# A change to a kernel

A Trainium2 kernel in raw Bass. Each change is traced through the code before it is run; then its result is given, and at the end why.

## The inputs

From the reference program:

~~~python
D_MODEL = 1024
BATCH = 1
SEQ = 512
DEPTH = 1
N_MEM = 256
CONV_CH = D_MODEL
CONV_WIDTH = 31
N_HEADS = 8
HEAD_DIM = D_MODEL // N_HEADS
ATTN_W = N_HEADS * HEAD_DIM
IDX_HEADS = 8
IDX_DIM = 64
TOPK_MAX = 256
Q_BLOCK = 128
X_HEADS = 4
X_HEAD_DIM = 128
X_W = X_HEADS * X_HEAD_DIM
D_FF = 4 * D_MODEL
EPS = 1e-6
IN_SIZES = (CONV_CH, CONV_CH, ATTN_W, ATTN_W, ATTN_W, IDX_HEADS * IDX_DIM, IDX_DIM, IDX_HEADS, D_MODEL, D_MODEL)
IN_WIDTH = sum(IN_SIZES)
ML_HEADS = 4
ML_QK = 64
ML_V = 128
ML_CONV = 4
ML_CHUNK = 64
MLA_HEADS = 8
MLA_NOPE = 64
MLA_ROPE = 32
MLA_V = 64
MLA_Q_RANK = 256
MLA_KV_RANK = 128
ROPE_THETA = 10000.0
D_FF_2 = 4 * D_MODEL
ML_WIDTH = ML_HEADS * ML_V
MLA_WIDTH = MLA_HEADS * MLA_V
MIX_WIDTH = ML_WIDTH + MLA_WIDTH
QK_COLS = 2 * ML_HEADS * ML_QK
GATE_COLS = 2 * ML_HEADS
IN_WIDTH_2 = QK_COLS + 2 * ML_WIDTH + GATE_COLS + MLA_Q_RANK + MLA_KV_RANK + MLA_ROPE
_drawn_inputs = setup_inputs
def setup_inputs(seed=0):
    out = dict(first_inputs(seed))
    for name, value in second_inputs(seed + 1).items():
        if name != "x":
            out[name + "_2"] = value
    return out
def setup_inputs(seed=0):
    import zlib
    import numpy as np
    out = dict(_drawn_inputs(seed))
    spreads = {}
    factors = {'norm_mix_g': 3.359,
     'b_gate': 8.0,
     'conv_ln_g': 5.128,
     'conv_ln_b': 5.342,
     'norm_x_g': 8.0,
     'norm_mem_g': 8.0,
     'conv_b_2': 15.195,
     'q_norm_2': 7.379,
     'kv_norm_2': 2.695,
     'norm_ffn_g': 4.187,
     'ml_head_norm_2': 7.511}
    for name, (base, spread) in spreads.items():
        noise = np.random.default_rng([zlib.crc32(name.encode()), seed]).standard_normal(out[name].shape)
        drawn = base * np.exp(spread * noise) if base else spread * noise
        out[name] = jnp.asarray(drawn.astype(out[name].dtype))
    for name, factor in factors.items():
        out[name] = (out[name] * factor).astype(out[name].dtype)
    return out
~~~

## The kernel

This version passes the check below. Parts that the changes do not touch are left out, as marked.

~~~python
from contextlib import ExitStack
import numpy as np
import concourse.bass as bass
from concourse import mybir
ALU = mybir.AluOpType
ACT = mybir.ActivationFunctionType
AX = mybir.AxisListType
F32 = mybir.dt.float32
F32R = mybir.dt.float32r
I32 = mybir.dt.int32
P = 128
D = 1024
KB = D // P
T = 512
# ... lines 15 to 20 left out
HEADS = 8
# ... lines 22 to 24 left out
XH = 4
ML_HEADS = 4
ML_QK = 64
ML_V = 128
ML_TAPS = 4
MLA_HEADS = 8
NOPE = 64
ROPE = 32
MLA_V = 64
FF_GROUPS = 4
RING = 4
# ... lines 36 to 41 left out
STAGES = [("MK", 4), ("MV", 4), ("QI", 4), ("KI", 1), ("C", 16), ("G", 16), ("V", 8), ("ATT", 16),
          ("CO", 8), ("AO", 8), ("MX", 8), ("QX", 4), ("OX", 4), ("FF1", 64), ("CQ", 2), ("CKV", 1),
          ("KR", 1), ("QK", 4), ("UQ", 2), ("UKV", 1), ("OA", 1), ("VM", 4), ("OM", 3), ("WO", 8), ("FF2", 64)]
CH = {}
_n = 0
for _name, _count in STAGES:
    CH[_name] = _n
    _n += _count
CHUNKS = _n
OUTS = [("MK", 4), ("MV", 2), ("QI", 4), ("KI", 1), ("C", 16), ("G", 16), ("V", 8), ("ATT", 16),
        ("CO", 8), ("AO", 8), ("MX", 8), ("QX", 4), ("OX", 8), ("FF1", 64), ("CQ", 2), ("CKV", 1),
        ("KR", 1), ("QK", 4), ("UQ", 8), ("UKV", 8), ("OA", 1), ("VM", 4), ("OM", 3), ("WO", 8), ("FF2", 64)]
# ... lines 54 to 70 left out
CONSTS = [("ident", P), ("ones", P), ("bias", T), ("maskT", P), ("misc", 8)]
CON = {}
_n = 0
for _name, _count in CONSTS:
    CON[_name] = _n
    _n += _count
NCONST = _n
EPS_COL, INV_COL, SIGN_COL, ONE_COL = 0, 1, 2, 3
TWO_PI = float(2 * np.pi)
PI_SAFE = float(np.nextafter(np.float32(np.pi), np.float32(0)))
PI_HI = 6.28125
PI_MID = float(np.float32(np.floor((TWO_PI - PI_HI) * 2.0 ** 21) / 2.0 ** 21))
PI_LO = float(np.float32(TWO_PI - PI_HI - PI_MID))
ROUND = 12582912.0
SEMAPHORES = """
angles centred cn_hi_done cn_ready cn_scaled conv_done convact_ready cq_squared f_hi f_ready f_sq
floors_done gains_ready gate_step gated gates_done gates_turned gcols_done hg_hi hg_ready ki_split
kr_moved kv_keys_done kv_odd kv_values_done late_landed ln_added ln_hi ln_inv ln_root ln_scaled ln_silu ln_squared
# ... lines 89 to 95 stand in the diff
uq_out vm_rows wi_copied wi_turned x2_done x2_gained y_pool y_scaled y_written rows_done
"""
CO_BESIDE = 3
ML_EVERY, ML_START = 7, 3
ML_END = ML_EVERY * (ML_HEADS - 1) + ML_START + 13
BESIDE = [3, 3, 2, 4, 4, 4, 4, 3, 3, 2, 0, 2, 2, 2, 1, 1, 2, 1, 2, 1, 1, 1, 2, 1, 2, 1, 1, 1]
BESIDE_DONE = {2: 0, 4: 1, 6: 2, 9: 3, 15: 4, 21: 5, 27: 6}
BESIDE_BANK = 7
CONV_AT = {0: 0, 1: 2, 5: 1, 8: 3}
SILU_AT = {4: (0, 2), 10: (1, 3)}
KEYS_AT = {0: (1,), 4: (2, 3), 8: (4, 5), 10: (6, 7)}
GATES_AT = 1
LN_MEAN_AT, LN_VAR_AT, LN_SCALE_AT, LN_SILU_AT, LN_SPLIT_AT = 4, 9, 12, 16, 17
MEM_SCALE_AT = 26
def program(nc, stream, xT, memT, cols_in, consts_in, pos_in, out):
    with ExitStack() as ctx:
        def sem(name):
            return ctx.enter_context(nc.semaphore(name))
        def at(name, shape, offset, dt=F32):
            return nc.alloc_sbuf_tensor_at(name, shape, dt, offset=offset)
        W0, A0, B0, C0 = 2048, 34816, 67584, 101376
        G0, H0, QK0, BIAS0, KX0, TMP0, CON0 = 134144, 166912, 183296, 191488, 199680, 207872, 220160
# ... lines 118 to 128 left out
        gate_c = at("gate_c", [P, KB, T], G0)
        gate_a = at("gate_a", [P, KB, T], G0 + 16384)
# ... lines 131 to 153 left out
        gcols = at("gcols", [P, 2, TB, ML_HEADS], small0 + 2528)
        fcols = at("fcols", [P, TB, ML_HEADS], small0 + 2656)
# ... lines 156 to 158 left out
        mem_raw = at("mem_raw", [P, KB, M], G0)
        mem_sq = at("mem_sq", [P, KB, M], G0 + 8192)
        mem_hi = at("mem_hi", [P, KB, M], G0 + 16384, F32R)
        mem_lo = at("mem_lo", [P, KB, M], G0 + 24576, F32R)
# ... lines 163 to 170 left out
        ln_rstd = at("ln_rstd", [P, T], small0 + 480)
        ln_sq = at("ln_sq", [P, KB, T], B0)
        qxT = at("qxT", [P, XH, T], G0)
        xo_hi = at("xo_hi", [P, XH, T], C0, F32R)
        xo_lo = at("xo_lo", [P, XH, T], C0 + 16384, F32R)
        ff_t = at("ff_t", [P, 2, T], TMP0)
        ff_f = at("ff_f", [P, 2, T], TMP0 + 4096)
        ssq_g = at("ssq_g", [P, T], TMP0 + 8192)
        sq_g = at("sq_g", [P, T], TMP0 + 10240)
        cq_sq = at("cq_sq", [P, 3, T], TMP0)
        cq_rstd = at("cq_rstd", [P, 2, T], TMP0 + 6144)
        cq = at("cq", [P, 3, T], C0)
        cn_hi = at("cn_hi", [P, 3, T], TMP0, F32R)
        cn_lo = at("cn_lo", [P, 3, T], C0 + 24576, F32R)
# ... lines 185 to 190 stand in the diff
        kh = at("kh", [P, MLA_HEADS, T], C0)
        gt = at("gt", [P, 6, T], B0)
        ropet = at("ropet", [P, 2, T], G0 + 24640)
        angle = at("angle", [P, 2, T], G0)
        rot = at("rot", [P, 2, T], B0 + 22528)
        krT = at("krT", [P, T], B0 + 26624)
        posi = at("posi", [P, T], G0 + 4096, I32)
        qrot = at("qrot", [P, 2, T], B0 + 28672)
        sT = at("sT", [P, 2, T], TMP0)
        decay = at("decay", [P, 2, T], B0 + 12288)
        negm_diag = at("negm_diag", [P, TB, P], B0 + 16384)
        mrow = at("mrow", [P, T], B0 + 18432)
        ml_square = at("ml_square", [P, T], B0 + 20480)
        ml_spread = at("ml_spread", [P, TB, P], C0 + 24576)
# ... lines 205 to 207 left out
        for k, hi, lo in ((4, B0 + 28672, B0 + 30720), (0, B0 + 2048, B0 + 4096), (5, C0 + 26624, C0 + 28672),
                          (6, C0 + 30720, B0 + 10240), (1, G0 + 28736, B0 + 26624)):
# ... lines 210 to 213 left out
        y_out = at("y_out", [P, KB, T], G0)
# ... lines 215 to 218 left out
        ident = con("ident", P)
# ... lines 220 to 225 left out
        w_lo_done = sem("w_lo_done")
# ... lines 227 to 234 left out
        sems = {n: sem(n) for n in SEMAPHORES.split()}
# ... lines 236 to 238 left out
        DSA_G, X_G, MLA_G = 0, HEADS, HEADS + XH
        def keys_of(G, qb):
            return M if X_G <= G < MLA_G else (qb + 1) * P
        def scale_of(G):
            if G < MLA_G:
                return float(P) ** -0.5
            return float(NOPE + ROPE) ** -0.5
        def bias_of(G, qb):
# ... lines 247 to 249 left out
            if G < X_G or G >= MLA_G:
                return con("bias", n, T - n)
            return con("bias", n, 0)
        def out_of(G):
            if G < X_G:
                return ps[2][:, :], c_hi[:, G, :], c_lo[:, G, :]
            if G < MLA_G:
                return ps[2][:, :], xo_hi[:, G - X_G, :], xo_lo[:, G - X_G, :]
            h = G - MLA_G
            r = slice(MLA_V * (h % 2), MLA_V * (h % 2) + MLA_V)
            return ps[2][r, :], mix_hi[ML_HEADS + h // 2][r, :], mix_lo[ML_HEADS + h // 2][r, :]
        def turned_bank(U):
            return ps[6 + U % 2] if U < 4 * MLA_G else ps[6]
# ... lines 263 to 265 left out
        def _(sp):
# ... lines 267 to 271 left out
            with sp.Fori(1, CHUNKS // RING) as i:
# ... lines 273 to 275 left out
                                 stream[bass.ds(RING * i + j, 1), :, :].rearrange("o p n -> (o p) n")
                                 ).then_inc(raw_landed[j], 16)
            for i in range(KB):
                if i in POOL_ADDS:
                    sp.wait_ge(sems["y_pool"], POOL_ADDS.index(i) + 1)
                else:
                    sp.wait_ge(sems["y_written"], len([j for j in range(i + 1) if j not in POOL_ADDS]))
                sp.dma_start(out[:, i, :], y_out[:, i, :]).then_inc(out_landed, 16)
            sp.wait_ge(out_landed, 16 * KB)
        @block.gpsimd
        def _(pool):
            nc.gpsimd.memset(conv_in[:, :, 0:PAD], 0.0).then_inc(sems["pad_zeroed"], 1)
            def remainder(c, j):
                pool.wait_ge(w_hi_done, c + 1)
                nc.gpsimd.tensor_tensor(w_lo[:, j, :], w_raw[:, j, :], w_hi[:, j, :].bitcast(F32),
# ... lines 291 to 299 stand in the diff
            for j in range(KB):
                nc.gpsimd.tensor_tensor(res[:, j, :], res[:, j, :], col("norm_final_g", j).to_broadcast([P, T]),
                                        ALU.mult).then_inc(sems["x2_gained"], 1)
            for j in range(KB):
                pool.wait_ge(sems["x2_gained"], j + 1)
                nc.gpsimd.tensor_tensor(res[:, j, :], res[:, j, :], rstd[:, :], ALU.mult).then_inc(sems["x2_done"], 1)
            def ml_lo(h):
                pool.wait_ge(sems["ml_hi"], h + 1)
                if h == 1:
                    pool.wait_ge(sems["rope_done"], MLA_HEADS)
                nc.gpsimd.tensor_tensor(mix_lo[h], hml[:, h % 2, :], mix_hi[h].bitcast(F32), ALU.subtract
                                        ).then_inc(sems["ml_ready"], 1)
            for c in range(CH["OM"], CH["WO"] + 1):
                remainder(c, c % RING)
            for h in range(ML_HEADS):
                ml_lo(h)
                if h < RING - 1:
                    remainder(CH["WO"] + 1 + h, 1 + h)
            with pool.Fori(mix + 1, last) as i:
                for j in range(RING):
                    remainder(RING * i + j, j)
            for j in range(AHEAD):
                remainder(CH["FF2"] + j, j)
            for j in range(1, KB):
                pool.wait_ge(sems["post_scaled"], j + 1)
                pool.wait_ge(sems["x2_done"], KB)
                nc.gpsimd.tensor_tensor(res[:, j, :], res[:, j, :], mixed[:, j, :], ALU.add
                                        ).then_inc(sems["post_added"], 1)
            remainder(CH["FF2"] + AHEAD, AHEAD)
            with pool.Fori(last + 1, CHUNKS // RING) as i:
                for j in range(RING):
                    remainder(RING * i + j, j)
# ... lines 332 to 336 left out
        def _(pe):
            def mm(o, l, r, start=True, stop=True):
                return nc.tensor.matmul(o, l, r, start=start, stop=stop)
            def three(o, wh, wl, xh, xl, start, stop):
                mm(o, wh, xh, start, False)
                mm(o, wh, xl, False, False)
                return mm(o, wl, xh, False, stop)
# ... lines 344 to 348 left out
            def chunk(c, slot, o, bank, hi, lo, width=T, ready=None, base=0, first=None, ks=range(KB)):
                if ks[0] == 0:
                    pe.wait_ge(w_lo_done, c + 1)
# ... lines 352 to 360 left out
            def stage(name, n, hi, lo, width=T, ready=None, base=0):
# ... lines 362 to 367 left out
                with pe.Fori(0, n // RING) as i:
# ... lines 369 to 371 left out
            def token_major(c0, o0, blocks, hi, lo, ready=None, base=0, beside=None):
                for t in range(RING):
# ... lines 374 to 376 left out
                    pe.wait_ge(w_lo_done, c0 + t + 1)
                    for b in range(blocks):
                        if t == 0:
                            bank_free(o0 + b)
                        for kk in range(2):
# ... lines 382 to 387 left out
                            mm(o, xh, wh, k == 0, False)
                            mm(o, xh, wl, False, False)
                            m = mm(o, xl, wh, False, k == KB - 1)
# ... lines 391 to 393 left out
            def stat(n, bank, parts, width=T):
                for k, (s, v, part) in enumerate(parts):
                    if s is not None:
                        pe.wait_ge(s, v)
                    m = mm(ps[bank][:, 0:width], ones, part, k == 0, k == len(parts) - 1)
                m.then_inc(sems["stat_ready"], 1)
            def token_scales(squares, src, n, part=None, last=None):
                if part in (None, 0):
# ... lines 402 to 404 left out
                    for tb in range(TB):
                        b = slice(tb * P, (tb + 1) * P)
                        m = mm(ps[STAT][:, tb:tb + 1], src[:, b], ones[:, 0:1], True, last is None)
                        if last is not None:
                            m = mm(ps[STAT][:, tb:tb + 1], last[1][:, b], ones[:, 0:1], False, True)
                    m.then_inc(sems["stat_ready"], 1)
                if part in (None, 1):
                    pe.wait_ge(sems["spread_done"], n)
                    for tb in range(TB):
                        m = mm(ps[5][:, tb * P:(tb + 1) * P], ones, spread[:, tb, :])
                    m.then_inc(sems["scales_ready"], 1)
            def attend(G0, n_heads, score, value, hook=None):
                n_units = 4 * n_heads
                def scores(n):
                    U, G, qb = 4 * G0 + n, G0 + n // 4, n % 4
                    if U >= 2:
                        pe.wait_ge(sems["p_ready"], U - 1)
                    score(G, qb, ps[4 + U % 2][:, 0:keys_of(G, qb)]).then_inc(sems["s_ready"], 1)
                def turn(n):
                    U, G, qb = 4 * G0 + n, G0 + n // 4, n % 4
                    pe.wait_ge(sems["p_scaled"], U + 1)
                    if U >= 2:
                        pe.wait_ge(sems["pT_copied"], U - 1 if U < 4 * MLA_G else U)
                    for kb in range(keys_of(G, qb) // P):
                        r = slice(kb * P, (kb + 1) * P)
                        m = nc.tensor.transpose(turned_bank(U)[:, r], probs[:, U % 2, r], ident)
                    m.then_inc(sems["pT_ready"], 1)
                def values_out(n):
                    U, G, qb = 4 * G0 + n, G0 + n // 4, n % 4
# ... lines 434 to 437 left out
                    for kb in range(nk):
                        m = mm(out_of(G)[0][:, qb * P:(qb + 1) * P], value(G, kb),
                               probsT[:, U % 2, kb * P:(kb + 1) * P], kb == 0, kb == nk - 1)
                    m.then_inc(sems["pv_done"], 1)
# ... lines 442 to 458 left out
            pe.wait_ge(sems["qi_split"], 2)
            stage("KI", 1, a_hi, a_lo)
            pe.wait_ge(sems["mem_added"], 3)
            mm(ps[4][:, 0:M], ones, mem_sq[:, 0, :])
            for b in range(MB):
                m = mm(ps[4][:, M + b:M + b + 1], mem_sq[:, 0, b * P:(b + 1) * P], ones[:, 0:1])
# ... lines 465 to 467 left out
            for tb in range(TB):
                m = nc.tensor.transpose(ps[5][:, tb * IDX_HEADS:(tb + 1) * IDX_HEADS],
                                        wi_rows[0:IDX_HEADS, tb * P:(tb + 1) * P],
                                        ident[0:IDX_HEADS, 0:IDX_HEADS])
            m.then_inc(sems["wi_turned"], 1)
            for n in range(3 * IDX_HEADS):
                qb, h = 1 + n // IDX_HEADS, n % IDX_HEADS
                r = slice(IDX_DIM * (h % 2), IDX_DIM * (h % 2) + IDX_DIM)
                if n >= 2:
                    pe.wait_ge(sems["relu_ready"], n - 1)
                o, keys, b = ps[6 + n % 2][:, 0:(qb + 1) * P], slice(0, (qb + 1) * P), slice(qb * P, (qb + 1) * P)
                if n == 0:
                    pe.wait_ge(sems["qi_split"], IDX_HEADS)
                    pe.wait_ge(sems["ki_split"], 2)
                mm(o, qi_parts[:, h, b], ki_hi[:, keys], True, False)
                mm(o, qi_parts[r, h, b], ki_lo[r, keys], False, True).then_inc(sems["logits_ready"], 1)
# ... lines 484 to 499 left out
            def dsa_score(G, qb, o):
                pe.wait_ge(evac_act, O["ATT"] + 2 * G + 2)
                return mm(o, qT[:, G % 2, qb * P:(qb + 1) * P], kT[:, G % 2, 0:(qb + 1) * P])
            def dsa_hook(n):
# ... lines 504 to 510 left out
                if n in (LN_MEAN_AT, LN_VAR_AT):
                    pe.wait_ge(sems["ln_added"], (KB - 1) * (1 if n == LN_MEAN_AT else 2))
                    mm(ps[3][:, :], ones, ln_rstd[:, :]).then_inc(sems["ln_sum"], 1)
# ... lines 514 to 537 left out
            def x_score(G, qb, o):
# ... lines 539 to 542 left out
                return mm(o, qxT[:, h, qb * P:(qb + 1) * P], kxT[:, h, :])
            attend(X_G, XH, x_score, lambda G, kb: vx[:, kb, (G - X_G) * P:(G - X_G + 1) * P], x_hook)
            for j in range(XH):
                c = CH["OX"] + j
                pe.wait_ge(w_lo_done, c + 1)
# ... lines 548 to 559 left out
            def feed_forward(name, s, hset, norm):
# ... lines 561 to 570 left out
                with pe.Fori(1, FF_GROUPS) as g:
# ... lines 572 to 577 left out
            stage("CQ", 2, a_hi, a_lo, ready=sems["hg_ready"], base=2 * KB)
# ... lines 579 to 583 left out
            for tb in range(TB):
                m = nc.tensor.transpose(ps[6][:, tb * P:(tb + 1) * P], ssq[:, tb * P:(tb + 1) * P], ident)
# ... lines 586 to 592 left out
            for t in range(2):
                c = CH["UQ"] + t
                pe.wait_ge(w_lo_done, c + 1)
                for j in range(4):
                    o = O["UQ"] + 4 * t + j
                    bank_free(o)
                    for k in range(2):
                        if t == 0 and j == 0:
                            pe.wait_ge(sems["cn_ready"], k + 1)
# ... lines 602 to 608 left out
            pe.wait_ge(w_lo_done, c + 1)
            pe.wait_ge(sems["cn_ready"], 3)
# ... lines 611 to 623 left out
            chunk(CH["OA"], CH["OA"] % RING, O["OA"], O["OA"] % RING, a_hi, a_lo)
            def turn_gates():
                pe.wait_ge(evac_dve, O["VM"] - DVE_FROM)
                pe.wait_ge(sems["gates_done"], 1)
                for tb in range(TB):
                    for i, row in enumerate((0, 3)):
                        c = (i * TB + tb) * ML_HEADS
                        m = nc.tensor.transpose(ps[3][:, c:c + ML_HEADS], gt[0:ML_HEADS, row, tb * P:(tb + 1) * P],
                                                ident[0:ML_HEADS, 0:ML_HEADS])
                m.then_inc(sems["gates_turned"], 1)
            def values_step(tb, k):
                c, o = CH["VM"] + k // 2, O["VM"] + tb
                if tb == 0 and k % 2 == 0:
                    pe.wait_ge(w_lo_done, c + 1)
# ... lines 638 to 642 left out
                mm(bank, xh, wh, k == 0, False)
                mm(bank, xh, wl, False, False)
                m = mm(bank, xl, wh, False, k == KB - 1)
                if tb == TB - 1 and k % 2 == 1:
                    m.then_inc(chunk_done, 1)
                elif k == KB - 1:
                    m.then_inc(sems["vm_rows"], 1)
            def gate_step(j, k):
                c, o = CH["OM"] + j, O["OM"] + j
                if k == 0:
                    pe.wait_ge(evac_dve, o - DVE_FROM)
                chunk(c, c % RING, None, BESIDE_BANK, a_hi, a_lo, ks=range(k, k + 1))
            def beside(n):
                for u in range(sum(BESIDE[:n]), sum(BESIDE[:n + 1])):
                    if u < TB * KB:
                        values_step(u // KB, u % KB)
                    else:
                        gate_step(u // KB - TB, u % KB)
            pe.wait_ge(evac_dve, O["OA"] - DVE_FROM)
# ... lines 662 to 684 stand in the diff
                    pe.wait_ge(sems["ml_sT"], u + 1)
                    if h == 0:
                        pe.wait_ge(evac_dve, O["VM"] + jb + 1 - DVE_FROM)
                    if jb == 0 and h >= 1:
                        pe.wait_ge(sems["ml_num"], h)
                        pe.wait_ge(sems["ml_gated"], h)
                    part = sT[:, u % 2, 0:T - jb * P]
                    mm(num[:, jb * P:T], v_ml[:, jb, h * ML_V:(h + 1) * ML_V], part, jb == 0, jb == TB - 1)
                    for qb in range(jb, TB):
                        m = mm(dn[:, qb:qb + 1], part[:, (qb - jb) * P:(qb - jb + 1) * P], ones[:, 0:1],
                               jb == 0 and qb == 0, jb == TB - 1)
                    m.then_inc(sems["ml_out"], 1)
                if st == 8:
                    pe.wait_ge(sems["ml_sq"], h + 1)
                    pe.wait_ge(sems["ml_den"], h + 1)
                    for tb in range(TB):
                        m = mm(dn[:, TB + tb:TB + tb + 1], ml_square[:, tb * P:(tb + 1) * P], ones[:, 0:1])
                    m.then_inc(sems["ml_sum"], 1)
                if st == 10:
                    pe.wait_ge(sems["ml_spread"], h + 1)
                    for tb in range(TB):
                        m = mm(dn[:, tb * P:(tb + 1) * P], ones, ml_spread[:, tb, :])
                    m.then_inc(sems["ml_scale"], 1)
            def ml_hook(n):
                if n == GATES_AT:
                    turn_gates()
                beside(n)
                for h in range(ML_HEADS):
                    ml_step(h, n - ML_START - ML_EVERY * h)
            def mla_score(G, qb, o):
                h = G - MLA_G
# ... lines 716 to 722 stand in the diff
            def wo_step(j, i):
                c, o, k = CH["WO"] + j, O["WO"] + j, order[i]
                if i == 0:
                    pe.wait_ge(w_lo_done, c + 1)
                    if j == 0:
                        pe.wait_ge(evac_dve, O["WO"] - DVE_FROM)
                    elif j == 1:
                        pe.wait_ge(sems["pT_copied"], 4 * (MLA_G + MLA_HEADS))
                    else:
                        bank_free(o)
                if j == 0 and k < ML_HEADS:
                    pe.wait_ge(sems["ml_ready"], k + 1)
                elif j == 0:
                    pe.wait_ge(sems["o_ready"], MLA_G + 2 * (k - ML_HEADS) + 2)
# ... lines 737 to 749 left out
            def norm_pre_mlp(k):
                pe.wait_ge(sems["res_sq"], 4 * KB + k + 1)
                mm(ps[STAT][:, :], ones, sq[:, k % 2, :], k == 0, k == KB - 1).then_inc(sems["post_summed"], 1)
# ... lines 753 to 756 left out
        def _(act):
# ... lines 758 to 775 left out
            def empty(c, o, dst, rows=slice(0, P), width=T, row_block=None):
# ... lines 777 to 781 left out
            def attend(G0, n_heads, hook=None, after=None):
                n_units = 4 * n_heads
                def exps(n):
                    U, G, qb = 4 * G0 + n, G0 + n // 4, n % 4
# ... lines 786 to 788 left out
                    r = slice(0, keys_of(G, qb))
                    A.activation(probs[:, U % 2, r], ps[4 + U % 2][:, r], ACT.Exp, bias=negmax[:, U % 2:U % 2 + 1],
                                 scale=-1.0, accum_out=rowsum[:, U % 2:U % 2 + 1]).then_inc(sems["p_ready"], 1)
                def turned(n):
                    U, G, qb = 4 * G0 + n, G0 + n // 4, n % 4
                    act.wait_ge(sems["pT_ready"], U + 1)
                    if U >= 2:
                        act.wait_ge(sems["pv_done"], U - 1)
                    r = slice(0, keys_of(G, qb))
                    A.copy(probsT[:, U % 2, r], turned_bank(U)[:, r]).then_inc(sems["pT_copied"], 1)
                def out_hi(G):
                    o, hi, _ = out_of(G)
                    act.wait_ge(sems["pv_done"], 4 * (G + 1))
                    if G == MLA_G + MLA_HEADS - 2:
# ... lines 803 to 806 left out
                for n in range(n_units):
# ... lines 808 to 812 left out
                    if n % 4 == 0 and n >= 4:
                        out_hi(G0 + n // 4 - 1)
                    if after is not None:
                        after(n)
                out_hi(G0 + n_heads - 1)
# ... lines 818 to 846 left out
            low, high = slice(0, IDX_DIM), slice(IDX_DIM, 2 * IDX_DIM)
# ... lines 848 to 895 left out
            def dsa_hook(n):
# ... lines 897 to 911 left out
                if n == LN_SILU_AT:
                    for k in range(KB):
                        act.wait_ge(sems["ln_scaled"], k + 1)
                        A.activation(conv_io[:, k, :], conv_io[:, k, :], ACT.Silu, bias=col("conv_ln_b", k)
# ... lines 916 to 923 left out
            act.wait_ge(sems["pv_done"], 4 * X_G)
# ... lines 925 to 931 left out
            def residual(e, hset, i, gain, dst_hi, done, src=None, gain_g=None):
# ... lines 933 to 936 left out
                if e == 4 and i >= 2:
                    act.wait_ge(sems["post_summed"], i - 1)
                elif e == 5 and i < 2:
                    act.wait_ge(sems["post_summed"], KB - 1 + i)
# ... lines 941 to 983 left out
            def feed_forward(name, s, last, beside=None):
                ff_group(name, s, 0, beside=beside)
                with act.Fori(1, FF_GROUPS - 1) as g:
# ... lines 987 to 989 left out
            act.wait_ge(sems["pv_done"], 4 * MLA_G)
            act.dma_start(posi[:, :], pos_in.to_broadcast([P, T])).then_inc(sems["late_landed"], 16)
            rr = slice(NOPE, NOPE + ROPE)
# ... lines 993 to 1000 left out
            round_to(CH["CQ"])
            root(4, rstd[:, :], STAT, 1.0 / D)
            round_to(CH["CQ"] + 1)
# ... lines 1004 to 1006 left out
            for i in range(3):
                act.wait_ge(evac_dve, O["CQ"] + i + 1 - DVE_FROM)
                A.activation(cq_sq[:, i, :], cq[:, i, :], ACT.Square).then_inc(sems["cq_squared"], 1)
                round_to(CH["CQ"] + 1 + i)
            act.wait_ge(evac_dve, O["KR"] + 1 - DVE_FROM)
            g4 = slice(0, ML_HEADS)
            A.activation(gt[g4, 0, :], krT[g4, :], ACT.Identity, bias=col("b_gates_2", 0, p1=ML_HEADS)
                         ).then_inc(sems["gate_step"], 1)
            A.copy(gt[g4, 1, :], krT[32:32 + ML_HEADS, :]).then_inc(sems["gate_step"], 1)
            act.wait_ge(sems["gate_step"], 2)
            A.activation(gt[g4, 2, :], gt[g4, 1, :], ACT.Abs, bias=col("b_gates_2", 1, p1=ML_HEADS)
                         ).then_inc(sems["gate_step"], 1)
            act.wait_ge(sems["gate_step"], 3)
            A.activation(gt[g4, 2, :], gt[g4, 2, :], ACT.Exp, scale=-1.0).then_inc(sems["gate_step"], 1)
            act.wait_ge(sems["gate_step"], 4)
            A.activation(gt[g4, 2, :], gt[g4, 2, :], ACT.Ln, bias=con("misc", 1, ONE_COL, p1=ML_HEADS)
                         ).then_inc(sems["gate_step"], 1)
            A.copy(rot[NOPE:NOPE + ROPE, 1, :], krT[96:128, :]).then_inc(sems["kr_moved"], 1)
# ... lines 1025 to 1033 left out
            def open_gate(j):
                act.wait_ge(evac_dve, (O["OA"] if j == 0 else O["OM"] + j - 1) + 1 - DVE_FROM)
                A.activation(ogate[:, j, :], ogate[:, j, :], ACT.Sigmoid).then_inc(sems["o_gated"], 1)
            for t in range(2):
                c, o = CH["UQ"] + t, O["UQ"] + 4 * t
                round_to(c)
                act.wait_ge(sems["uq_out"], 3 * t + 3)
                A.copy(qh[0:NOPE, 4 * t + 1, :], ps[(o + 2) % RING][NOPE:2 * NOPE, :]).then_inc(sems["q_moved"], 1)
                act.wait_ge(chunk_done, c + 1)
                A.copy(qh[0:NOPE, 4 * t + 3, :], ps[(o + 3) % RING][NOPE:2 * NOPE, :]).then_inc(sems["q_moved"], 1)
                act.wait_ge(sems["rope_q"], t + 1)
                if t == 1:
                    for j in range(4):
                        act.wait_ge(sems["kv_keys_done"], j + 1)
                        A.copy(kh[0:NOPE, 2 * j + 1, :], ps[(O["UKV"] + j) % RING][NOPE:2 * NOPE, :]
                               ).then_inc(sems["kv_odd"], 1)
                for i in range(4):
                    A.copy(qh[rr, 4 * t + i, :], qrot[ROPE * i:ROPE * (i + 1), t, :]).then_inc(sems["q_roped"], 1)
            round_to(CH["UKV"])
            round_to(CH["OA"])
            open_gate(0)
            round_to(CH["VM"])
            def ml_step(h, st):
# ... lines 1057 to 1061 left out
                if 2 <= st < 2 + TB:
                    jb = st - 2
                    u = 4 * h + jb
# ... lines 1065 to 1067 left out
                    g = gcols[:, 0, jb, h:h + 1]
                    m = A.activation(decay[:, u % 2, 0:P], negm_diag[:, jb, :], ACT.Exp, bias=g)
                    if jb < TB - 1:
                        m = A.activation(decay[:, u % 2, P:T - jb * P], mrow[:, (jb + 1) * P:T], ACT.Exp,
# ... lines 1072 to 1079 left out
                    act.wait_ge(sems["ml_var"], h + 1)
                    A.activation(mcol[:, 3, :], mcol[:, 2, :], ACT.Sqrt).then_inc(sems["ml_root"], 1)
                if st == 11:
                    act.wait_ge(sems["ml_gated"], h + 1)
                    if h == 2:
                        act.wait_ge(chunk_done, CH["WO"])
                    A.copy(mix_hi[h], hml[:, h % 2, :]).then_inc(sems["ml_hi"], 1)
            cast_at = {9: CH["VM"] + 2, 10: CH["VM"] + 3, 11: CH["OM"], 16: CH["OM"] + 1, 22: CH["OM"] + 2, 28: CH["WO"]}
            def ml_hook(n):
                if n == GATES_AT + 1:
                    act.wait_ge(sems["gcols_done"], 1)
                    A.activation(fcols[:, :, :], gcols[:, 1, :, :], ACT.Exp, scale=-1.0).then_inc(sems["floors_done"], 1)
                if n in cast_at:
                    round_to(cast_at[n])
                for h in range(ML_HEADS):
# ... lines 1095 to 1101 stand in the diff
            for n in range(4 * MLA_HEADS, ML_END):
                ml_hook(n)
            for j in range(KB):
                round_to(CH["WO"] + j)
                if j < KB - 1:
                    residual(3, None, j, None, None, (evac_dve, O["WO"] + j + 1 - DVE_FROM), src=mixed)
                else:
                    act.wait_ge(chunk_done, CH["WO"] + j + 1)
                    act.wait_ge(sems["ssq_added"], 4 * KB - 2)
                    A.activation(sq[:, j % 2, :], ps[(O["WO"] + j) % RING][:, :], ACT.Square).then_inc(sems["res_sq"], 1)
            root(8, ncol[:, :], STAT, 1.0 / D, TB)
            for j in range(KB):
                residual(4, 3, j, col("norm_pre_mlp_2", j), a_hi,
                         (sems["post_added"], j) if j else (sems["post_first"], 1))
            root(9, rstd[:, :], STAT, 1.0 / D, sums=(sems["post_summed"], KB))
# ... lines 1117 to 1120 left out
        def _(dve):
# ... lines 1122 to 1128 left out
            def spread_columns(c, dst, done):
                for tb in range(TB):
                    m = V.tensor_scalar(dst[:, tb, :], ident, c[:, tb:tb + 1], None, ALU.mult)
# ... lines 1132 to 1140 left out
            def attend(G0, n_heads, hook=None):
                n_units = 4 * n_heads
                def mask(n):
                    U, G, qb = 4 * G0 + n, G0 + n // 4, n % 4
                    b = U % 2
                    dve.wait_ge(sems["s_ready"], U + 1)
                    if U >= 2:
                        dve.wait_ge(sems["p_ready"], U - 1)
                    r = slice(0, keys_of(G, qb))
# ... lines 1150 to 1152 left out
                def normalise(n):
                    U, G, qb = 4 * G0 + n, G0 + n // 4, n % 4
                    b = U % 2
                    dve.wait_ge(sems["p_ready"], U + 1)
# ... lines 1157 to 1159 left out
                    V.tensor_scalar(p, p, rowinv[:, b:b + 1], None, ALU.mult).then_inc(sems["p_scaled"], 1)
                mask(0)
                mask(1)
                for n in range(n_units):
# ... lines 1164 to 1168 left out
                    if n % 4 == 0 and n >= 4:
                        out_lo(G0 + n // 4 - 1)
                out_lo(G0 + n_heads - 1)
# ... lines 1172 to 1195 left out
            low, high = slice(0, IDX_DIM), slice(IDX_DIM, 2 * IDX_DIM)
            def split_indexer(j):
                dve.wait_ge(evac_act, O["QI"] + j + 1)
                bank = ps_of(O["QI"] + j)
                for n, (own, other) in enumerate(((low, high), (high, low))):
                    if j < 4:
                        V.tensor_tensor(qi_parts[other, 2 * j + n, :], bank[own, :],
                                        qi_parts[own, 2 * j + n, :].bitcast(F32), ALU.subtract
                                        ).then_inc(sems["qi_split"], 1)
# ... lines 1205 to 1210 left out
            for n, half in enumerate((4, 2, 1)):
# ... lines 1212 to 1251 left out
            dve.wait_ge(sems["pad_zeroed"], 1)
            dve.wait_ge(sems["stat_root"], 2)
            with dve.Fori(0, KB // 2) as r:
# ... lines 1255 to 1260 left out
                for k in range(TAPS):
                    for e in range(2):
# ... lines 1263 to 1265 left out
                        if k == 0:
# ... lines 1267 to 1269 left out
                            continue
# ... lines 1271 to 1409 left out
            def feed_forward(name, s, dst, last, beside=None):
                ff_group(name, s, 0, dst, beside=beside)
                with dve.Fori(1, FF_GROUPS - 1) as g:
# ... lines 1413 to 1423 left out
            rr = slice(NOPE, NOPE + ROPE)
# ... lines 1425 to 1429 left out
            def rotary(j):
# ... lines 1431 to 1434 left out
                if KB < j < KB + 3:
# ... lines 1436 to 1440 left out
                    for i, part in enumerate((PI_HI, PI_MID, PI_LO)):
# ... lines 1442 to 1462 left out
            for i in range(2):
                dve.wait_ge(chunk_done, CH["CQ"] + i + 1)
                V.tensor_tensor(cq[:, i, :], ps_of(O["CQ"] + i), rt[:, :], ALU.mult).then_inc(evac_dve, 1)
# ... lines 1466 to 1471 left out
            V.memset(qk_in[:, :, 0:ML_TAPS - 1], 0.0).then_inc(sems["qk_pad"], 1)
            dve.wait_ge(sems["qk_pad"], 1)
# ... lines 1474 to 1477 left out
            taps = [0]
            def qk_conv(j):
                dve.wait_ge(evac_dve, O["QK"] + j + 1 - DVE_FROM)
                for k in range(ML_TAPS):
                    x, w = qk_in[:, j, k:k + T], col("conv_w_2", j * ML_TAPS + k)
                    if k == 0:
                        V.tensor_scalar(qk_ml[:, j, :], x, w, col("conv_b_2", j), ALU.mult, ALU.add
                                        ).then_inc(sems["ml_conv"], 1)
                    else:
                        dve.wait_ge(sems["ml_conv"], taps[0])
                        V.scalar_tensor_tensor(out=qk_ml[:, j, :], in0=x, scalar=w, in1=qk_ml[:, j, :],
                                               op0=ALU.mult, op1=ALU.add).then_inc(sems["ml_conv"], 1)
                    taps[0] += 1
            qk_out(0)
            inverse(6, cq_rstd[:, 0, :])
            inverse(7, cq_rstd[:, 1, :])
            qk_out(1)
            for i in range(3):
                g = col("q_norm_2", i) if i < 2 else col("kv_norm_2")
                V.scalar_tensor_tensor(out=cq[:, i, :], in0=cq[:, i, :], scalar=g, in1=cq_rstd[:, i // 2, :],
                                       op0=ALU.mult, op1=ALU.mult).then_inc(sems["cn_scaled"], 1)
            qk_out(2)
            g4 = slice(0, ML_HEADS)
            steps = [0]
            def chained(ins):
                ins.then_inc(sems["row_step"], 1)
# ... lines 1504 to 1509 stand in the diff
                                ).then_inc(sems["cn_ready"], 1)
            dve.wait_ge(sems["kr_moved"], 1)
            dve.wait_ge(sems["rope_step"], 15)
            chained(V.tensor_tensor(rot[rr, 0, :], krT[rr, :], cosT[rr, :], ALU.mult))
            chained(V.tensor_tensor(rot[rr, 1, :], rot[rr, 1, :], sinT[rr, :], ALU.mult))
            chained(V.tensor_tensor(krT[rr, :], rot[rr, 0, :], rot[rr, 1, :], ALU.add))
            qk_out(3)
            dve.wait_ge(sems["gate_step"], 5)
            chained(V.tensor_scalar(gt[g4, 1, :], gt[g4, 1, :], col("b_gates_2", 1, p1=ML_HEADS), 0.0,
                                    ALU.add, ALU.min))
            chained(V.tensor_tensor(gt[g4, 1, :], gt[g4, 1, :], gt[g4, 2, :], ALU.subtract))
            chained(V.tensor_tensor_scan(gt[g4, 3, :], gt[g4, 1, :], gt[g4, 5, :], 0.0, ALU.add, ALU.add))
            for t in range(2):
                o = O["UQ"] + 4 * t
                for i, table in enumerate((cosT, sinT)):
# ... lines 1525 to 1530 left out
                for i in range(2):
                    dve.wait_ge(sems["q_moved"], 2 * t + i + 1)
                    V.tensor_copy(qh[0:NOPE, 4 * t + 2 * i, :], ps_of(o + 2 + i)[0:NOPE, :]).then_inc(evac_dve, 1)
            V.tensor_copy(kh[rr, 0, :], krT[rr, :]).then_inc(sems["rope_done"], 1)
            for j in range(4):
                dve.wait_ge(sems["kv_odd"], j + 1)
                V.tensor_copy(kh[0:NOPE, 2 * j, :], ps_of(O["UKV"] + j)[0:NOPE, :]).then_inc(evac_dve, 1)
# ... lines 1538 to 1543 left out
            chained(V.tensor_tensor(gt[g4, 0, :], gt[g4, 0, :], gt[g4, 3, :], ALU.subtract))
            chained(V.tensor_tensor_scan(gt[g4, 4, :], gt[g4, 5, :], gt[g4, 0, :], 0.0, ALU.add, ALU.max))
            V.tensor_tensor(gt[g4, 3, :], gt[g4, 3, :], gt[g4, 4, :], ALU.add).then_inc(sems["gates_done"], 1)
            def gate_out(j, bank):
                V.tensor_tensor(ogate[:, j, :], bank, rt[:, :], ALU.mult).then_inc(evac_dve, 1)
            dve.wait_ge(chunk_done, CH["OA"] + 1)
            gate_out(0, ps_of(O["OA"]))
# ... lines 1551 to 1562 left out
            def ml_step(h, st):
# ... lines 1564 to 1572 left out
                if 3 <= st < 3 + TB:
                    jb = st - 3
                    u = 4 * h + jb
                    dve.wait_ge(sems["ml_s"], u + 1)
# ... lines 1577 to 1579 left out
                    w = slice(0, T - jb * P)
                    V.scalar_tensor_tensor(out=sT[:, u % 2, w], in0=ps[3][:, w], scalar=float(ML_QK) ** -0.5,
                                           in1=decay[:, u % 2, w], op0=ALU.mult, op1=ALU.mult
                                           ).then_inc(sems["ml_sT"], 1)
                if st == 7:
                    dve.wait_ge(sems["ml_out"], 4 * (h + 1))
                    dve.wait_ge(sems["floors_done"], 1)
                    for i, sign in enumerate((-1.0, 1.0)):
# ... lines 1588 to 1602 left out
                    V.scalar_tensor_tensor(out=mcol[:, 2, :], in0=ps[1][:, TB:2 * TB], scalar=1.0 / ML_V,
                                           in1=mcol[:, 1, :], op0=ALU.mult, op1=ALU.add).then_inc(sems["ml_var"], 1)
                if st == 9:
                    dve.wait_ge(sems["ml_root"], h + 1)
                    V.reciprocal(mcol[:, 3, :], mcol[:, 3, :]).then_inc(sems["ml_inv"], 1)
                    dve.wait_ge(sems["ml_inv"], h + 1)
                    spread_columns(mcol[:, 3, :], ml_spread, sems["ml_spread"])
                if st == 10:
                    dve.wait_ge(sems["ml_scale"], h + 1)
                    dve.wait_ge(sems["ml_num"], h + 1)
                    V.tensor_tensor(hm, hm, ps[1][:, :], ALU.mult).then_inc(sems["ml_gated"], 1)
            def ml_hook(n):
                for h in range(ML_HEADS):
                    ml_step(h, n - ML_START - ML_EVERY * h)
                for h in KEYS_AT.get(n, ()):
# ... lines 1618 to 1623 stand in the diff
                                  ps[3][:, 0:2 * TB * ML_HEADS].rearrange("p (i t h) -> p i t h", i=2, t=TB)
                                  ).then_inc(sems["gcols_done"], 1)
                if n in BESIDE_DONE:
                    beside_out(BESIDE_DONE[n])
            attend(MLA_G, MLA_HEADS, ml_hook)
            for n in range(4 * MLA_HEADS, ML_END):
                ml_hook(n)
            for j in range(KB):
                dve.wait_ge(chunk_done, CH["WO"] + j + 1)
                if j == KB - 1:
                    dve.wait_ge(sems["res_sq"], 4 * KB)
                V.tensor_copy(mixed[:, j, :], wo_bank(j)[:, :]).then_inc(evac_dve, 1)
                add_square(3, j)
            token_scales(8, 2)
            for j in range(KB):
                V.scalar_tensor_tensor(out=mixed[:, j, :], in0=mixed[:, j, :], scalar=col("norm_post_mix_2", j),
                                       in1=ps[5][:, :], op0=ALU.mult, op1=ALU.mult).then_inc(sems["post_scaled"], 1)
                if j == 0:
                    dve.wait_ge(sems["x2_done"], KB)
                    dve.wait_ge(sems["post_scaled"], 1)
                    V.tensor_tensor(res[:, 0, :], res[:, 0, :], mixed[:, 0, :], ALU.add).then_inc(sems["post_first"], 1)
# ... lines 1645 to 1666 left out
def _stream(i):
    w1, w2 = i["w_in"][0], i["w_in_2"][0]
    kv, chunks = i["wx_kv"][0], []
    def blocks(w, n, c0=0):
        chunks.extend(_block(w, slice(c0 + P * j, c0 + P * (j + 1))) for j in range(n))
    def rows(w, c0):
        chunks.extend(_block(w[2 * P * t:2 * P * (t + 1)], slice(c0, c0 + T)) for t in range(4))
# ... lines 1674 to 1698 left out
    for j in range(XH):
        chunks.append(np.concatenate([_block(wo, slice(P * (2 * j + r), P * (2 * j + r + 1))) for r in range(2)], 1))
# ... lines 1701 to 1705 left out
    o0 = 2 * ML_HEADS * ML_QK
    o1 = o0 + ML_HEADS * ML_V
    o2 = o1 + ML_HEADS * ML_V
    o3 = o2 + 2 * ML_HEADS
# ... lines 1710 to 1714 left out
    kr[:, 0:ML_HEADS] = w2[:, o2:o2 + ML_HEADS]
    kr[:, 32:32 + ML_HEADS] = w2[:, o2 + ML_HEADS:o3]
    kr[:, 64:96] = w2[:, o5:]
    kr[:, 96:112] = w2[:, o5 + ROPE // 2:]
    kr[:, 112:128] = w2[:, o5:o5 + ROPE // 2]
# ... lines 1720 to 1722 left out
    per = NOPE + ROPE
    uq = uq.reshape(2 * P, MLA_HEADS, per)
    for h in range(0, MLA_HEADS, 4):
        rotated = uq[:, h:h + 4, NOPE:]
        swapped = np.concatenate([rotated[:, :, ROPE // 2:], rotated[:, :, 0:ROPE // 2]], 2)
        plain = uq[:, h:h + 4, 0:NOPE].reshape(2 * P, 4 * NOPE)
        parts = [rotated.reshape(2 * P, P), swapped.reshape(2 * P, P), plain[:, 0:P], plain[:, P:]]
        chunks.append(np.concatenate([_block(w, slice(0, P)) for w in parts], 1))
    ukv = i["w_ukv_2"][0].reshape(P, MLA_HEADS, NOPE + MLA_V)
    chunks.append(np.concatenate([ukv[:, :, 0:NOPE].reshape(P, -1), ukv[:, :, NOPE:].reshape(P, -1)], 1))
    blocks(w2, 1, o1)
    rows(w2, o0)
    blocks(w2, ML_HEADS - 1, o1 + P)
# ... lines 1736 to 1739 left out
def _packed(i):
    c = np.zeros((P, NCOLS), np.float32)
    for name, n in COLS:
# ... lines 1743 to 1746 left out
        elif name == "b_gates_2":
            c[0:ML_HEADS, COL[name]:COL[name] + 2] = i[name][0].reshape(2, ML_HEADS).T
# ... lines 1749 to 1751 left out
def _constants():
    c = np.zeros((P, NCONST), np.float32)
    c[:, CON["ident"]:CON["ident"] + P] = np.eye(P, dtype=np.float32)
# ... lines 1755 to 1761 left out
    inv = (1.0 / (np.float32(10000.0) ** (np.arange(0, ROPE, 2, dtype=np.float32) / ROPE))).astype(np.float32)
    c[:, misc + INV_COL] = np.tile(inv, P // (ROPE // 2))
    c[:, misc + SIGN_COL] = np.tile(np.repeat([-1.0, 1.0], ROPE // 2), P // ROPE)
# ... lines 1765 to 1788 left out
~~~

## The check

Each version is built for the chip and then run in the instruction-level simulator with its race detector on. The run must end, and the outputs must be finite and agree with the reference within bounds. A version can fail by a data race, a semaphore race, a deadlock, NaN or inf, wrong values, a read of memory that it has not written, or a refusal by the build. The simulator fills memory that was never written with NaN and refuses most reads of bytes that still belong to an earlier tile.

## Change 1, to the kernel above

~~~diff
--- before.py
+++ after.py
@@ -89,7 +89,7 @@
 ln_sum logits_ready mean2 mem_added mem_scaled mem_squared mix_added mix_hi mix_ready ml_conv ml_decay
 ml_den ml_diag ml_floor ml_gated ml_hi ml_inv ml_mrow ml_num ml_out ml_ready ml_root ml_rows ml_s ml_sT
 ml_scale ml_spread ml_sq ml_sum ml_var norm2 o_gated o_hi o_ready ox_first pT_copied pT_ready p_inv
-p_ready p_scaled pad_zeroed post_added post_first post_scaled post_summed pv_done q_moved q_roped qi_split qk_pad
+p_ready p_scaled pad_zeroed q_zeroed qk_rows_zeroed post_added post_first post_scaled post_summed pv_done q_moved q_roped qi_split qk_pad
 qk_silu relu_ready res_sq res_sqg rope_done rope_q rope_step row_step rstd_ready rt_cols rt_done
 rt_turned s_masked s_ready scales_ready score_added score_masked sines spread_done squares squares_added
 ssq_added ssqg_added start_hi start_ready start_scaled stat_ready stat_root tap_done topk_done topk_step
@@ -185,6 +185,7 @@
         ogate = at("ogate", [P, ML_HEADS, T], C0 + 16384)
         qk_in = at("qk_in", [P, 4, ML_TAPS - 1 + T], G0)
         qk_ml = at("qk_ml", [P, 4, T], G0 + 8256)
+        q_ml = [at(f"q_ml{h}", [P, T], o) for h, o in enumerate((G0, G0 + 4128, G0 + 2080, G0 + 6208))]
         v_ml = at("v_ml", [P, TB, ML_HEADS * ML_V], G0 + 16448)
         v_mla = [at(f"v_mla{i}", [P, TB // 2, MLA_HEADS * MLA_V], o) for i, o in enumerate((B0 + 22528, G0 + 24640))]
         qh = at("qh", [P, MLA_HEADS, T], BIAS0)
@@ -291,9 +292,22 @@
                                         ALU.subtract).then_inc(w_lo_done, 1)
             last = CH["FF2"] // RING
             mix = CH["WO"] // RING
-            with pool.Fori(0, CH["OA"] // RING) as i:
+            spare = slice(NOPE + ROPE, P)
+            with pool.Fori(0, CH["CQ"] // RING) as i:
                 for j in range(RING):
                     remainder(RING * i + j, j)
+            pool.wait_ge(sems["pv_done"], 4 * MLA_G)
+            pool.wait_ge(w_lo_done, CH["CQ"] // RING * RING)
+            nc.gpsimd.memset(qh[spare, :, :], 0.0).then_inc(sems["qk_rows_zeroed"], 1)
+            pool.wait_ge(sems["qk_rows_zeroed"], 1)
+            for c in range(CH["CQ"] // RING * RING, CH["UQ"]):
+                remainder(c, c % RING)
+            pool.wait_ge(sems["cn_ready"], 3)
+            pool.wait_ge(w_lo_done, CH["UQ"])
+            nc.gpsimd.memset(kh[spare, :, :], 0.0).then_inc(sems["qk_rows_zeroed"], 1)
+            pool.wait_ge(sems["qk_rows_zeroed"], 2)
+            for c in range(CH["UQ"], CH["OA"]):
+                remainder(c, c % RING)
             for c in range(CH["OA"], CH["OM"]):
                 remainder(c, c % RING)
             pool.wait_ge(sems["rstd_ready"], 8)
@@ -662,23 +676,22 @@
             pe.wait_ge(sems["rstd_ready"], 8)
             num, dn, shared = ps[0], ps[1], ps[3]
             def ml_step(h, st):
-                r = slice(ML_QK * (h % 2), ML_QK * (h % 2) + ML_QK)
                 if st == 0:
                     if h >= 1:
                         pe.wait_ge(sems["ml_sT"], 4 * h)
                     else:
                         pe.wait_ge(sems["gcols_done"], 1)
-                    mm(shared[:, :], ident[0:ML_HEADS, h:h + 1].to_broadcast([ML_HEADS, P]), gt[0:ML_HEADS, 4, :]
+                    mm(shared[:, :], ident[:, h:h + 1].to_broadcast([P, P]), gt[:, 4, :]
                        ).then_inc(sems["ml_rows"], 1)
                 if 3 <= st < 3 + TB:
                     jb = st - 3
                     if jb == 0:
                         pe.wait_ge(sems["ml_mrow"], h + 1)
-                        pe.wait_ge(sems["qk_silu"], 2 if h < 2 else 4)
+                        pe.wait_ge(sems["qk_silu"], 3 if h < 2 else 6)
                     else:
                         pe.wait_ge(sems["ml_sT"], 4 * h + jb)
-                    mm(shared[:, 0:T - jb * P], qk_ml[r, 2 + h // 2, jb * P:(jb + 1) * P],
-                       qk_ml[r, h // 2, jb * P:T]).then_inc(sems["ml_s"], 1)
+                    mm(shared[:, 0:T - jb * P], qk_ml[:, 2 + h // 2, jb * P:(jb + 1) * P],
+                       q_ml[h][:, jb * P:T]).then_inc(sems["ml_s"], 1)
                 if 4 <= st < 4 + TB:
                     jb = st - 4
                     u = 4 * h + jb
@@ -716,7 +729,8 @@
                 if qb == 0:
                     pe.wait_ge(sems["rope_done"], h + 1)
                     pe.wait_ge(sems["q_roped"], h + 1)
-                return mm(o, qh[0:NOPE + ROPE, h, qb * P:(qb + 1) * P], kh[0:NOPE + ROPE, h, 0:(qb + 1) * P])
+                return mm(o, qh[:, h, qb * P:(qb + 1) * P], kh[:, h, 0:(qb + 1) * P])
+            pe.wait_ge(sems["qk_rows_zeroed"], 2)
             attend(MLA_G, MLA_HEADS, mla_score,
                    lambda G, kb: v_mla[kb // 2][:, kb % 2, (G - MLA_G) * MLA_V:(G - MLA_G + 1) * MLA_V], ml_hook)
             order = (4, 5, 6, 0, 1, 2, 7, 3)
@@ -1095,7 +1109,13 @@
                     ml_step(h, n - ML_START - ML_EVERY * h)
                 for i, j in enumerate(SILU_AT.get(n, ())):
                     act.wait_ge(sems["ml_conv"], ML_TAPS * (len(SILU_AT[4]) * (n > 4) + i + 1))
-                    A.activation(qk_ml[:, j, :], qk_ml[:, j, :], ACT.Silu).then_inc(sems["qk_silu"], 1)
+                    if j >= 2:
+                        A.activation(qk_ml[:, j, :], qk_ml[:, j, :], ACT.Silu).then_inc(sems["qk_silu"], 1)
+                        continue
+                    act.wait_ge(sems["q_zeroed"], 2 * (j + 1))
+                    for e in range(2):
+                        r = slice(ML_QK * e, ML_QK * e + ML_QK)
+                        A.activation(q_ml[2 * j + e][r, :], qk_ml[r, j, :], ACT.Silu).then_inc(sems["qk_silu"], 1)
                 if BESIDE_DONE.get(n - 1, 0) >= TB:
                     open_gate(BESIDE_DONE[n - 1] - TB + 1)
             attend(MLA_G, MLA_HEADS, after=ml_hook)
@@ -1504,6 +1524,7 @@
                 steps[0] += 1
                 dve.wait_ge(sems["row_step"], steps[0])
             chained(V.memset(gt[g4, 5, :], 0.0))
+            chained(V.memset(gt[:, 4, :], 0.0))
             for i in range(3):
                 dve.wait_ge(sems["cn_hi_done"], i + 1)
                 V.tensor_tensor(cn_lo[:, i, :], cq[:, i, :], cn_hi[:, i, :].bitcast(F32), ALU.subtract
@@ -1618,6 +1639,10 @@
                     V.tensor_copy(kh[rr, h, :], krT[rr, :]).then_inc(sems["rope_done"], 1)
                 if n in CONV_AT:
                     qk_conv(CONV_AT[n])
+                    if CONV_AT[n] >= 2:
+                        for e in range(2):
+                            V.memset(q_ml[2 * (CONV_AT[n] - 2) + e][ML_QK * (1 - e):ML_QK * (2 - e), :], 0.0
+                                     ).then_inc(sems["q_zeroed"], 1)
                 if n == GATES_AT:
                     dve.wait_ge(sems["gates_turned"], 1)
                     V.tensor_copy(gcols[:, :, :, :],
~~~

### Trace

1. The diff in order.
- SEMAPHORES gains `q_zeroed` and `qk_rows_zeroed`.
- `q_ml` is four [128, 512] fp32 tiles at G0, G0+4128, G0+2080 and G0+6208, over `qk_in`.
- Pool: the chunk loop is split at CQ and UQ, with memsets of partitions 96 to 127 of `qh` and `kh`.
- PE `ml_step`: the row matmul contracts 128 partitions of `gt` row 4. The score matmul reads all of `qk_ml` and `q_ml[h]`. The `qk_silu` thresholds become 3 and 6.
- PE `mla_score`: 128 partitions instead of 96, after a wait on `qk_rows_zeroed` 2.
- ACT: Silu for j = 0, 1 writes `q_ml` by halves, after `q_zeroed`.
- DVE: one more chained memset, on `gt[:, 4, :]`.
- DVE: zero halves of `q_ml` after convolutions 2 and 3.

2. Do the `q_ml` tiles overlap live bytes? A `qk_in` row is 515 × 4 = 2060 bytes, so the rows start at 0, 2060, 4120 and 6180 and end at 8240. The tiles cover [0, 2048), [4128, 6176), [2080, 4128) and [6208, 8256). They are disjoint, and the last ends where `qk_ml` begins (G0+8256). Tiles 0 and 1 lie inside rows 0 and 2. Tile 2 lies in row 1 plus the first 8 bytes of row 2, and tile 3 lies in row 3 plus 16 bytes of gap.

3. Are those rows read out before they are overwritten? `CONV_AT = {0: 0, 1: 2, 5: 1, 8: 3}`. At n=1, after convolution 2, DVE zeroes `q_ml[0][64:128]` and `q_ml[1][0:64]`. Rows 0 and 2 have been convolved, and rows 1 and 3 are untouched by [0, 2048) and [4128, 6176). At n=8, after convolution 3, it zeroes tiles 2 and 3; rows 1, 2 and 3 are done.

4. Can a memset overtake the last tap's read? For `q_ml[1]` the last tap of convolution 2 reads row 2, one memset goes between, and no wait stands there. This is write after read on one engine. The Trainium skill's PSUM page calls the engine's queue strict FIFO, and the VectorE page has the next op start after the previous one's pipe flush, earlier when not held. Its stale-data warning concerns read after write: a later read that misses an earlier write. Here the earlier instruction is the reader, so its elements stream in ahead of the later write. Nothing reads the zeroes on DVE itself. No fault follows.

5. Does ACT write `q_ml` too early? At n=4, j=0 it waits `ml_conv` 4, which covers convolution 0 only, then `q_zeroed` 2 × (0+1) = 2. Those increments come from the n=1 memsets, behind convolution 2 on the same queue, so row 2 has been read when ACT writes `q_ml[1][64:128]`. The code relies on such queue order elsewhere: `ml_decay`-style chains put `then_inc` only on the last `m`. ACT's halves, [0:64] of tile 0 and [64:128] of tile 1, are the complement of the zeroed ones. At n=10, j=1 waits `ml_conv` 4 × (2+0+1) = 12 and `q_zeroed` 4, met by the n=8 memsets. DVE's hooks at n=1 and n=8 wait on nothing from ACT's n=4 or n=10 that would close a cycle here.

6. Do the counts match? The n=4 pair (0, 2) posts 2 + 1 = 3 `qk_silu`; n=10 posts 3 more, 6. PE waits 3 for h < 2 and 6 otherwise. For h=0 the score takes `qk_ml[:, 2]` against `q_ml[0]`, whose rows 64 to 127 are zero, so the other head's keys add nothing. For h=3, `q_ml[3]` is zero in rows 0 to 63 and `qk_ml[:, 3]` carries head 3 in 64 to 127. The values agree with the old K=64 product. Both operands are written on all 128 partitions.

7. Does `gt` row 4 hold NaN? The new `V.memset(gt[:, 4, :], 0.0)` covers 128 partitions, then the max scan writes partitions 0 to 3, each `chained` with a wait. PE at st=0 waits `gcols_done` for h=0, posted later by DVE. `ident[:, h]` is 1 only at partition h, so the sum is the old one. Row 4 is B0+8192 to B0+10240. Of the printed neighbours, `mix_lo[0]` ends at B0+6144, `mix_lo[6]` starts at B0+10240 and `decay` at B0+12288; none overlaps. `mix` for k = 2, 3, 7 is placed in left-out lines.

8. Does the extra `row_step` shift another wait? `chained` uses its own `steps[0]`, which moves with the increment. No printed line elsewhere waits on `row_step`; left-out lines cannot be judged.

9. Are all chunks still split once? The stage sums give CQ = 165, UQ = 173, OA = 176. `Fori(0, 41)` covers 0 to 163, the next loop 164 to 172, the next 173 to 175, and the old loop resumes at 176. Slots stay `c % RING`: 164 takes 0, 172 takes 0, 173 takes 1. The waits on `w_lo_done` at 164 and 173 equal the numbers already posted.

10. Does Pool's wait on `cn_ready` 3 deadlock? Chunk 173 and later have no low part until then. `cn_ready` needs CQ, CKV and, through `qk_out(2)` before it on DVE, chunk 171. All of 165 to 172 are split before the wait. PE's own waits on `cn_ready` stand in the UQ and UKV stages, after these. Ring slots reload from the low parts: chunk 176 needs that of 172, present, and 177 needs that of 173. ACT asks past that only from its UQ loop on, where t=0 waits `uq_out` 3, itself behind `cn_ready`. ACT's lines 1025 to 1033 are left out, but no printed dependence leads from `cn_ready` back to chunk 173.

11. Is the `qh` memset safe? `qh` is 16384 bytes from BIAS0 to TMP0, covering the BIAS0 and KX0 areas. Pool waits `pv_done` 4·MLA_G, the end of the cross attention, so readers up to that attention are past. Between then and UQ, no printed tile lies in those bytes; lines 131 to 153 could hold one. Rows 96 to 127 are never written by the later copies (0 to 63 and `rr` 64 to 95).

12. Is the `kh` memset safe? `kh` at C0 covers `cq` (6144 bytes) and `xo_hi`. `cn_ready` 3 follows DVE's `cn_lo` reads and, through `cn_hi_done`, ACT's reads of `cq`. `cn_lo` at C0+24576 and `ogate` at C0+16384 are outside. PE waits `qk_rows_zeroed` 2 before `attend(MLA_G, …)`, so all 32 extra rows of both operands are zero. A GpSimd memset of SBUF from partition 96 over 32 partitions touches no PSUM and stays in range.

13. Other limits: no SBUF growth, and two more semaphores out of the 256 on the core, of which some are reserved. The broadcast `ident` column keeps its form at 128 rows. PSUM banks and start flags are unchanged.

14. Weighing. No printed line leads to a race, a hang or wrong values. The riskiest access is `q_ml[1]` over `qk_in` row 2, closed by `act.wait_ge(sems["q_zeroed"], 2 * (j + 1))` behind the convolution on DVE's queue. What remains open is the left-out tile placements over G0 after n=8, over BIAS0 and KX0 during FF1, and over B0+8192. A race there would be the likeliest failure. The forecast is a pass.

Verdict before the run: it passes the check (chance of passing: 77 in 100).

### Result

The version failed with a data race.

~~~text
RaceCondition: Single-core race (core 0)
WRITE(q_ml1_118) without proper synchronization with prior op READ(qk_in_115) which is DVE instruction #983, but this WRITE is only synchronized with DVE instructions through #982.
Prior Instruction I-11039 : DVE TensorScalarPtr wait:S[ml_conv]>=7 out=[dt.float32@qk_ml_116_set+1024:[[2048, 128], [1, 512]]] in=[dt.float32@qk_in_115_set+1033:[[2060, 128], [1, 512]], dt.float32@cols_74_set+347:[[389, 128], [1, 1]], dt.float32@qk_ml_116_set+1024:[[2048, 128], [1, 512]]] op0=AluOpType.mult reverse0=False op1=AluOpType.add reverse1=False apply_transpose=False is_tensor_scalar_addr=False is_scalar_tensor_tensor=True is_tensor_tensor_scan=False negate_second_output=False  update:S[ml_conv]++1
Current Instruction I-11041 : DVE Memset out=[dt.float32@q_ml1_118_set:[[512, 64], [1, 512]]] mode=Const constant=0  update:S[q_zeroed]++1
~~~

## Trying a fix

The prior op waits `ml_conv` 7 and reads `qk_in` from element 1033 = 2 × 515 + 3: row 2, tap 3, the eighth tap, since `CONV_AT` runs convolution 0 and then 2. The current op zeroes `q_ml[1]` on partitions 0 to 63, at G0+4128 inside row 2 (G0+4120 on). The change's `V.memset(q_ml[...])` has no wait behind that tap; DVE's last wait covers seven taps only, so #982. Step 4 saw this place but took queue order as enough. The memset must wait for `ml_conv` 8, which is `taps[0]` when `qk_conv` returns. The same slip stands at n=8, where `q_ml[3]` lies over row 3 behind convolution 3; there `taps[0]` is 16. One wait ahead of the loop mends both; ACT's halves are ordered through `q_zeroed`.

~~~diff
--- before.py
+++ after.py
@@ -1641,4 +1641,5 @@
                     qk_conv(CONV_AT[n])
                     if CONV_AT[n] >= 2:
+                        dve.wait_ge(sems["ml_conv"], taps[0])
                         for e in range(2):
                             V.memset(q_ml[2 * (CONV_AT[n] - 2) + e][ML_QK * (1 - e):ML_QK * (2 - e), :], 0.0
~~~

The waits become `ml_conv` 8 and 16, each posted by taps already queued ahead on DVE, so no deadlock can follow. Both memset pairs then come after every read of the rows they cover, and ACT inherits that order through `q_zeroed` 2 and 4. No count or space changes. The remaining risk is a second fault hidden so far, likely a left-out tile placed over G0 while PE still reads `q_ml`. A pass is likelier. Chance of passing: 80 in 100.

The patched version passed the check.

The pass confirms the cause, and the one added wait cures the fault for the check. It covers the n=1 and n=8 pairs together, so the n=8 gap was not shown failing alone. The wait takes back nothing of what the change set out to do. The forecast's left-out tile over G0 was a guess that did not show. The patched version was not run on a chip.

## Why change 1 failed

The check's rule, from the message, is that DVE program order does not order a write after an earlier DVE read; a wait or an explicit drain does. Before the change no zeroing memset stood behind the taps, and Silu worked in place on `qk_ml`, not on `qk_in`'s bytes.

Under the held model on the Trainium skill's VectorE page, the second memset starts in another quadrant than the first, so it waits for earlier Vector instructions.

On a chip. Only the checker objects to this; by the code and the pages no harm to the result on a chip follows (not run).

The trace in hindsight. Step 4 named the exact pair, "For `q_ml[1]` the last tap of convolution 2 reads row 2, one memset goes between, and no wait stands there", and then closed it with "No fault follows". It assumed that queue order is enough for the check. The stale-data warning it cited covers read after write and grants no such order, and step 4 itself noted that an op that is not held can start earlier.

The printed `qk_conv` settled the matter: from a convolution's second tap on, each tap's wait covers the taps before it, and nothing after the loop waits for the final one.

Step 3's "Rows 0 and 2 have been convolved" at n=1, for row 2, and its "done" at n=8, for row 3, take issue for completion; rows 1 and 2 are indeed done by n=8, since the taps of convolution 3 wait past `ml_conv` 12. Step 5's "so row 2 has been read" does not rest on step 4. ACT waits `ml_conv` 4 and `q_zeroed` 2, and the `q_zeroed` increments come from the memsets behind that tap on DVE's queue, so its write to `q_ml[1][64:128]` was ordered after the tap already; the patched version keeps that order through `q_zeroed`. Step 5's `ml_decay` comparison proves nothing about DVE's own memset behind DVE's tap.

Step 14 picked the right bytes, `q_ml[1]` over `qk_in` row 2, but called them closed by ACT's wait on `q_zeroed`, which cannot order DVE's own memset after DVE's tap.

To carry over. When a change puts a new tile over the bytes of an input that the same engine has just read, compare the last semaphore value waited on with the increment posted by the last reader; this checker does not accept DVE program order for a write after a read.
